# A change to a kernel

A Trainium2 kernel in raw Bass. Each change is traced through the code before it is run; then its result is given, and at the end why.

## The inputs

From the reference program:

~~~python
D_MODEL = 1024
BATCH = 1
SEQ = 128
DEPTH = 1
DEC_BATCH = 1
DEC_SEQ = 512
PAST_LEN = 128
GRID_W = 64
POS_BASE = 10000.0
N_DIR = 2
CONV_W = 4
LN_EPS = 1e-5
RMS_EPS = 1e-6
H_A = 4
DK_A = 128
DV_A = 128
QK_A = H_A * DK_A
W_A = H_A * DV_A
QKV_A = 2 * QK_A + W_A
CHUNK_A = 64
W_B = 512
NB_B = 4
BW_B = W_B // NB_B
LRU_C = 8.0
H_C = 4
DK_C = 128
DV_C = 128
QK_C = H_C * DK_C
W_C = H_C * DV_C
CHUNK_C = 64
N_GROUPS = 4
E_PER_GROUP = 8
N_EXPERTS = N_GROUPS * E_PER_GROUP
TOP_K = 2
D_EXPERT = 256
DN_ALPHA = (2 * DEPTH) ** 0.25
DN_BETA = (8 * DEPTH) ** -0.25
IN_SIZES = (QKV_A, W_B, W_A, N_DIR * H_A, N_DIR * H_A, W_B, QK_C, QK_C, W_C, W_C, N_DIR * H_C, N_DIR * H_C, 3 * D_MODEL)
N_IN = sum(IN_SIZES)
kernel_name = 'hybrid_bidir_deltanet_rglru_mlstm_hmoe_step'
~~~

The reference program's inputs, by name, type and shape:

~~~text
x_prompt: float32 [1, 128, 1024]
x_sample: float32 [1, 512, 1024]
state_delta: float32 [1, 1, 2, 4, 128, 128]
state_lru: float32 [1, 1, 2, 512]
state_mlstm_C: float32 [1, 1, 2, 4, 128, 128]
state_mlstm_n: float32 [1, 1, 2, 4, 128]
state_mlstm_m: float32 [1, 1, 2, 4]
c: float32 [1, 1024]
c_ctx: float32 [1024]
w_mod: float32 [1, 1024, 6144]
b_mod: float32 [1, 6144]
w_in: float32 [1, 1024, 8224]
conv_a: float32 [1, 4, 1536]
delta_a_log: float32 [1, 2, 4]
delta_dt_bias: float32 [1, 2, 4]
delta_norm: float32 [1, 128]
conv_b_w: float32 [1, 4, 512]
conv_b_b: float32 [1, 512]
lru_wa: float32 [1, 2, 4, 128, 128]
lru_ba: float32 [1, 2, 512]
lru_wx: float32 [1, 2, 4, 128, 128]
lru_bx: float32 [1, 2, 512]
lru_lambda: float32 [1, 2, 512]
mlstm_bi: float32 [1, 2, 4]
mlstm_bf: float32 [1, 2, 4]
mlstm_norm: float32 [1, 512]
w_pa: float32 [1, 512, 1024]
w_pb: float32 [1, 512, 1024]
w_pc: float32 [1, 512, 1024]
w_out: float32 [1, 1024, 1024]
ln1_g: float32 [1, 1024]
ln1_b: float32 [1, 1024]
ln2_g: float32 [1, 1024]
ln2_b: float32 [1, 1024]
w_rg: float32 [1, 1024, 4]
b_rg: float32 [1, 4]
w_re: float32 [1, 1024, 32]
b_re: float32 [1, 32]
w_e1: float32 [1, 32, 1024, 256]
w_e3: float32 [1, 32, 1024, 256]
w_e2: float32 [1, 32, 256, 1024]
~~~

## The kernel

This version passes the check below. Parts that the changes do not touch are left out, as marked.

~~~python
import math
import concourse.bass as bass
from concourse import mybir
F32 = mybir.dt.float32
I32 = mybir.dt.int32
ALU = mybir.AluOpType
ACT = mybir.ActivationFunctionType
AX = mybir.AxisListType.X
P = 128
D = 1024
KD = D // P
T_CTX, T_LAT = 128, 512
T = T_CTX + T_LAT
NT = T // P
H = 4
HD = 128
# ... lines 17 to 25 left out
C_ID, C_TRI, C_ONE, C_NEG, C_SU, C_IOTA, C_COL = 0, 128, 384, 512, 768, 896, 1536
# ... lines 27 to 43 left out
class Steps:
    def __init__(self, nc, name, labels):
        self.sem = nc.alloc_semaphore(name)
        self.at = {x: n + 1 for n, x in enumerate(labels)}
        self.n, self.count = 0, len(labels)
        assert len(self.at) == len(labels), name
    def step(self, *label):
        self.n += 1
        assert self.at[label] == self.n, (label, self.at[label], self.n)
        return self.sem
    def after(self, *label):
        return self.at[label]
# ... lines 56 to 60 left out
    def after(self, *label, turn):
        return (turn + 1) * self.count + self.at[label]
def program(nc, A, O, stop=99):
    cursor = [0]
    def sb(name, shape, dt=F32):
        n = 4
        for s in shape[1:]:
            n *= s
        off = cursor[0]
        cursor[0] = off + (n + 31) // 32 * 32
        assert cursor[0] <= 229344, (name, cursor[0])
        return nc.alloc_sbuf_tensor_at(name, list(shape), dt, offset=off)
    cursor[0] = (nc.sbuf_base + 63) // 64 * 64
    bank = [nc.alloc_psum_tensor(f"bank{i}", [P, 512], F32) for i in range(8)]
    def bc(ap, *shape):
        return ap.to_broadcast(list(shape))
    def heads(ap, n=HD):
        return ap.rearrange("p (h i) -> p h i", h=H)
    cst = sb("cst", [P, N_CONST])
    lev_off = cursor[0]
# ... lines 81 to 84 left out
    modc = sb("modc", [P, 48, 2])
    smg = sb("smg", [P, NT, 32])
# ... lines 87 to 92 left out
    ident = cst[:, C_ID:C_ID + P]
    tri = [cst[:, C_TRI + P * d:C_TRI + P * d + P] for d in range(2)]
    ones = cst[:, C_ONE:C_ONE + P]
    neg = [cst[:, C_NEG + P * d:C_NEG + P * d + P] for d in range(2)]
# ... lines 97 to 219 left out
                dve.wait_ge(vs.sem, vs.after("modc", 2 + q))
# ... lines 221 to 236 left out
                    pe.wait_ge(vs.sem, vs.after("modc", 2))
# ... lines 238 to 339 left out
    with nc.Block("proj1", no_gpsimd_drain=True) as block:
# ... lines 341 to 505 left out
        def _(dve):
# ... lines 507 to 513 left out
            dve.tensor_copy(smg[:], bank[6][:, 0:160].rearrange("p (t s) -> p t s", s=32)).then_inc(v1.step("sm", 0), 1)
            dve.wait_ge(v1.sem, v1.after("sm", 0))
            dve.tensor_tensor(spx[:, 0:40].rearrange("p (t s) -> p t s", s=8), smg[:, :, 8:16],
                              bc(row[:, R_DT:R_DT + 8].unsqueeze(1), P, NT, 8), ALU.add).then_inc(v1.step("sm", 1), 1)
            dve.tensor_tensor(spx[:, 40:80].rearrange("p (t s) -> p t s", s=8), smg[:, :, 24:32],
                              bc(row[:, R_BF:R_BF + 8].unsqueeze(1), P, NT, 8), ALU.add).then_inc(v1.step("sm", 2), 1)
            dve.tensor_tensor(smg[:, :, 16:24], smg[:, :, 16:24],
                              bc(row[:, R_BI:R_BI + 8].unsqueeze(1), P, NT, 8), ALU.add).then_inc(v1.step("sm", 3), 1)
# ... lines 522 to 528 left out
            dve.scalar_tensor_tensor(smg[:, :, 8:16], spx[:, 0:40].rearrange("p (t s) -> p t s", s=8), -1.0,
                                     bc(ea[:].unsqueeze(1), P, NT, 8), ALU.mult, ALU.mult).then_inc(v1.step("sm", 7), 1)
# ... lines 531 to 534 left out
            dve.tensor_scalar(smg[:, :, 0:8], smg[:, :, 0:8], 0.5, 0.5, ALU.mult, ALU.add).then_inc(v1.step("sm", 11), 1)
# ... lines 536 to 618 left out
            dve.tensor_scalar(modc[:, 32:40, :], modc[:, 32:40, :], 1.0, None, ALU.add).then_inc(v1.step("scale2", 0), 1)
# ... lines 620 to 627 left out
    KEYS, QUERIES = [4, 5, 6, 7], [0, 1, 2, 3]
# ... lines 629 to 644 left out
    u1_off = cursor[0]
# ... lines 646 to 651 left out
    cursor[0] = qc_off
    qc = sb("qc", [P, H, T])
    kc = nc.alloc_sbuf_tensor_at("kc", [P, H, T], F32, offset=base0 + 8 * CW * 4)
    HN = HD + 4
# ... lines 656 to 672 stand in the diff
    got_s = nc.alloc_semaphore("got_delta_state")
    got_n = nc.alloc_semaphore("got_n_blocks")
    n_sent = nc.alloc_semaphore("n_blocks_sent")
    x_sent = nc.alloc_semaphore("x_blocks_sent")
    got_d = [nc.alloc_semaphore(f"got_inverse{b}") for b in range(2)]
    got_z, got_o = nc.alloc_semaphore("got_z_block"), nc.alloc_semaphore("got_o_block")
    def tile_of(g, d):
        return g if d == 0 or g == 0 else NT - g
    def both(*names):
        return [(x, g, d) for g in range(NT) for x in names for d in range(2)]
    def pair(x, g):
        return [(x, g, 0), (x, g, 1)]
    DONE = [0, 2, 3, 1, 4]
    DENSE = [("q", j) for j in range(4)] + [("k", j) for j in range(4)] + [("v", t) for t in range(NT)] + [("z", j) for j in range(4)]
    pd = Steps(nc, "qkvz_tensor", DENSE)
    ad = Steps(nc, "qkvz_scalar", DENSE)
# ... lines 689 to 699 left out
    lp = [("gcs",), ("sum", KEYS[0]), ("grow",)] + [("sum", i) for i in KEYS[1:]] + [("kk", t) for t in range(NT)]
    lp += [("sum", i) for i in QUERIES] + [(x, t) for x in ("v", "k") for t in range(NT)]
    lp += [("f5", 0), ("x5", 0)] + pair("dT", 0) + [("f6", 0)] + pair("ks", 0) + [("x6", 0)]
    la = [("ln", i, j) for i in KEYS for j in range(2)] + [("rsqrt", i) for i in KEYS] + [("eg",)]
# ... lines 704 to 710 stand in the diff
    lv += [("x5", 0)] + pair("w", 0) + [("x6", 0)]
    for g in range(NT):
        more = g + 1 < NT
        lp += pair("qk", g) + pair("u", g) + ([("f5", g + 1)] if more else []) + pair("kdu", g) + ([("x5", g + 1)] if more else []) + pair("o", g)
        lp += pair("dT", g + 1) + [("f6", g + 1)] + pair("ks", g + 1) + [("x6", g + 1)] if more else []
        la += pair("egb", g) + pair("qdec", g) + pair("u", g) + ([("f5", g + 1)] + pair("vb", g + 1) + pair("kd", g + 1)
                                                                 + pair("dT", g + 1) + [("f6", g + 1)] if more else [])
        lv += pair("B", g) + pair("qd", g) + pair("qkm", g) + sil("a", g) + pair("s", g) + ([("x5", g + 1)] if more else []) + sil("b", g) + pair("o", g)
        lv += (pair("w", g + 1) + [("x6", g + 1)] if more else []) + sil("c", g)
    lp += [("og", 0)] + [("rms", t) for t in DONE] + [("og", 1), ("og", 2)] + [("kt", t) for t in range(NT)] + [("og", 3)]
    la += [("osq", t) for t in DONE] + [("oln", t) for t in DONE] + [("ors", t) for t in DONE] + [("og", j) for j in range(4)]
    lv += [x for t in DONE for x in (("on", t), ("oz", t))] + [("kt", t) for t in range(NT)]
    lg = [("d", 0, 0)] + [("dt", 0, d) for d in range(2)] + [("d", 0, 1), ("one",)] + [("dt", 1, d) for d in range(2)]
    for g in range(1, NT):
        lg += (pair("dt", g) if g > 1 else []) + pair("d", g)
    v3, a3 = Steps(nc, "delta_vector", lv), Steps(nc, "delta_scalar", la)
    p3, g3 = Steps(nc, "delta_tensor", lp), Steps(nc, "delta_gpsimd", lg)
# ... lines 728 to 736 left out
    with nc.Block("delta", no_gpsimd_drain=True) as block:
        @block.sync
        def _(sp):
            def load_decays(t):
                for d in range(2):
                    sp.dma_start(decays[t % 4][d][:], g_dram[d, t].partition_broadcast(P)).then_inc(got_g[t], 16)
            def reload_decays(g):
                for d in range(2):
                    if g:
# ... lines 746 to 752 stand in the diff
            for t in range(NT):
                sp.wait_ge(v3.sem, v3.after("N", t, 1))
                if t == 0:
# ... lines 756 to 772 left out
            def load_inverse(g):
# ... lines 774 to 777 left out
                for d in range(2):
                    t = tile_of(g, d)
                    for r in range(4):
                        b = slice(BS * r, BS * r + BS)
                        src = (x_dram if d else xt_dram)[d, t].rearrange("h r i j -> r i h j")[r]
                        sp.dma_start(heads(dt_[g % 2][d][:])[b, :, b], src).then_inc(got_d[g % 2], 16)
                    for r in ((1, 3) if d else (0, 2)):
                        b = slice(BS * r, BS * r + BS)
                        src = (xt_dram if d else x_dram)[d, t].rearrange("h r i j -> r i h j")[r]
                        sp.dma_start(heads(dd_[d][:])[b, :, b], src).then_inc(got_d[g % 2], 16)
# ... lines 788 to 808 left out
        def _(pe):
            def dense_units():
                for n, (kind, j) in enumerate(DENSE):
# ... lines 812 to 826 left out
                    for k in range(KD):
# ... lines 828 to 834 left out
                        if k == KD - 1:
                            mm.then_inc(pd.step(kind, j), 1)
# ... lines 837 to 841 left out
            def kt(t, h):
                return qkv[:, 4 + h, ctok(t)]
            def hd(t, h):
# ... lines 845 to 859 stand in the diff
            for t in range(NT):
                if t == 0:
                    fill("prep", 1)
                    pe.wait_ge(v3.sem, v3.after("norm", 7))
                if t >= 2:
                    pe.wait_ge(v3.sem, v3.after("N", t - 2, 1))
                for h in range(H):
                    mm = pe.matmul(hd(bank[4 + t % 2], h), kt(t, h), kt(t, h), start=True, stop=True)
# ... lines 868 to 956 left out
            for g in range(NT):
                more = g + 1 < NT
                for d in range(2):
# ... lines 960 to 964 left out
                    mm.then_inc(p3.step("qk", g, d), 1)
# ... lines 966 to 1011 left out
            def square_sum(t):
# ... lines 1013 to 1018 left out
                pe.matmul(r_bank(n % 2)[:, :], ones, osq[:, t, :], start=True, stop=True).then_inc(p3.step("rms", t), 1)
# ... lines 1020 to 1035 left out
        def _(act):
            def evac(*slot):
                for n in finished[slot]:
                    kind, j = DENSE[n]
                    lat, ctx = dense_banks(n)
                    act.wait_ge(pd.sem, pd.after(kind, j))
                    if kind == "z":
                        act.activation(yA[:, j, P:T], lat[:, :], ACT.Tanh, scale=0.5)
                        act.activation(yA[:, j, 0:P], ctx[:, 0:P], ACT.Tanh, scale=0.5).then_inc(ad.step(kind, j), 1)
                    elif kind == "v":
                        act.activation(vc_tm[:, j, :, 0:HD], heads(lat[:, :]), ACT.Copy).then_inc(ad.step(kind, j), 1)
                    else:
                        to, scale = (qc, 1.0) if kind == "q" else (kc, HD ** -0.5)
                        act.activation(to[:, j, P:T], lat[:, :], ACT.Copy, scale=scale)
                        act.activation(to[:, j, 0:P], ctx[:, 0:P], ACT.Copy, scale=scale).then_inc(ad.step(kind, j), 1)
            def hs(t, h):
                return t[:, P * h:P * h + P]
            def weigh(g):
# ... lines 1054 to 1063 left out
                for d in range(2):
# ... lines 1065 to 1067 left out
                    for h in range(H):
                        at = 80 + 20 * d + 4 * t + h
                        ins = act.activation(hs(kd_[d], h), hs(k_tm[:, t, :], h), ACT.Copy, scale=eg[:, at:at + 1])
# ... lines 1071 to 1076 left out
            def rsqrt(i):
                act.wait_ge(a3.sem, a3.after("ln", i, 1))
                act.activation(rs[i], rs[i], ACT.Exp, scale=-0.5).then_inc(a3.step("rsqrt", i), 1)
            for m, i in enumerate(KEYS):
                log_sums(m, i)
# ... lines 1082 to 1088 stand in the diff
                    a_ = decays[t % 4][d]
                    act.wait_ge(v3.sem, v3.after("A", t, d))
                    act.activation(a_[:], a_[:], ACT.Exp, scale=-1.0).then_inc(a3.step("dec", t, d), 1)
                if t < 4:
                    act.wait_ge(v3.sem, v3.after("norm", 7))
# ... lines 1094 to 1107 left out
            act.wait_ge(v3.sem, v3.after("norm", QUERIES[-1]))
# ... lines 1109 to 1126 left out
            for g in range(NT):
                more = g + 1 < NT
                for d in range(2):
                    act.wait_ge(v3.sem, v3.after("B", g, d))
                    act.activation(qd_[d][:], qd_[d][:], ACT.Exp).then_inc(a3.step("egb", g, d), 1)
                for d in range(2):
                    act.activation(qk_[d][:], qk_[d][:], ACT.Exp).then_inc(a3.step("qdec", g, d), 1)
# ... lines 1134 to 1155 left out
            for t in DONE:
                act.wait_ge(a3.sem, a3.after("oln", t))
                act.activation(orms[:, t, :], orms[:, t, :], ACT.Exp, scale=-0.5).then_inc(a3.step("ors", t), 1)
# ... lines 1159 to 1179 left out
                for d in range(2):
                    pool.memset(dd_[d][:], 0.0).then_inc(g3.step("d", g, d), 1)
        @block.vector
        def _(dve):
# ... lines 1184 to 1195 stand in the diff
            def norms(which):
                for i in which:
# ... lines 1198 to 1204 stand in the diff
                    if d == 0:
                        dve.wait_ge(got_g[t], 32)
                    for h in range(H):
# ... lines 1208 to 1214 stand in the diff
            dve.tensor_tensor(nbx[:, 40:80], nbx[:, 0:40], eg[:, 0:40], ALU.mult).then_inc(v3.step("nbe"), 1)
            norms(KEYS)
            for t in range(NT):
                if t + 1 < NT:
                    arg(t + 1)
                for d in range(2):
                    dve.wait_ge(p3.sem, p3.after("kk", t))
                    dve.wait_ge(a3.sem, a3.after("dec", t, d))
                    for h in range(H):
                        at = 20 * d + 4 * t + h
                        ins = dve.scalar_tensor_tensor(n_all[:, t, d, h, :], hs(bank[4 + t % 2], h), nbx[:, at:at + 1], hs(decays[t % 4][d], h),
# ... lines 1226 to 1267 left out
            def weighted(g):
                for d in range(2):
# ... lines 1270 to 1272 left out
                    for h in range(H):
                        at = 40 + 20 * d + 4 * t + h
                        ins = dve.scalar_tensor_tensor(hs(w_[d], h), hs(r_bank(d), h), nbx[:, at:at + 1], hs(w_[d], h), ALU.mult, ALU.add)
                    ins.then_inc(v3.step("w", g, d), 1)
            def silu_z(*slot):
                for n in finished[slot]:
                    kind, j = DENSE[n]
# ... lines 1280 to 1287 left out
            for g in range(NT):
# ... lines 1289 to 1299 left out
                for d in range(2):
                    dve.wait_ge(a3.sem, a3.after("egb", g, d))
                    dve.tensor_tensor(heads(qd_[d][:]), heads(qd_[d][:]), qkv[:, 0:4, ctok(tile_of(g, d))], ALU.mult).then_inc(v3.step("qd", g, d), 1)
                for d in range(2):
                    dve.wait_ge(a3.sem, a3.after("qdec", g, d))
                    dve.wait_ge(p3.sem, p3.after("qk", g, d))
# ... lines 1306 to 1309 left out
                for d in range(2):
                    t = tile_of(g, d)
                    dve.wait_ge(p3.sem, p3.after("kdu", g, d))
                    for h in range(H):
                        at = 40 + 8 * t + 4 * d + h
# ... lines 1315 to 1319 left out
                for d in range(2):
                    t = tile_of(g, d)
                    dve.wait_ge(p3.sem, p3.after("o", g, d))
                    if t in seen:
                        if (g, d) == (0, 1):
                            dve.wait_ge(v3.sem, v3.after("o", 0, 0))
                        dve.tensor_tensor(yC[:, :, tok(t)], yC[:, :, tok(t)], heads(o_bank(d)[:, :]), ALU.add).then_inc(v3.step("o", g, d), 1)
                    else:
                        dve.tensor_copy(yC[:, :, tok(t)], heads(o_bank(d)[:, :])).then_inc(v3.step("o", g, d), 1)
# ... lines 1329 to 1333 left out
            for t in DONE:
                dve.wait_ge(a3.sem, a3.after("ors", t))
                o_, z_ = yC[:, :, tok(t)], yA[:, :, tok(t)]
                dve.scalar_tensor_tensor(o_, o_, vec[:, V_DN:V_DN + 1], heads(orms[:, t, :]), ALU.mult, ALU.mult).then_inc(v3.step("on", t), 1)
                dve.wait_ge(v3.sem, v3.after("on", t))
# ... lines 1339 to 1355 left out
    am_, pt_, kw_ = (two(x) for x in ("ml_am", "ml_pt", "ml_kw"))
    t1_, c_ = ([sb(f"{x}{d}", [P, H, HN]) for d in range(2)] for x in ("ml_t1", "ml_c"))
    w_out = nc.alloc_sbuf_tensor_at("w_out", [P, KD, D], F32, offset=stage2_keep)
    cursor[0] = max(cursor[0], stage2_keep + KD * D * 4)
    stage5_keep = cursor[0]
    sm = two("ml_sm", 48)
# ... lines 1362 to 1369 stand in the diff
    mrt = sb("mrt", [64, P])
    sg = sb("sg", [P, 2, T])
    pr = sb("pr", [P, T])
    acc = sb("acc", [P, T])
    assert cursor[0] <= stage2_keep + 45248 and stage2_keep + 45248 + 6144 <= qc_off
    w_c = [nc.alloc_sbuf_tensor_at(f"w_c{i}", [P, KD + 4, P], F32, offset=o) for i, o in enumerate(
        (ring_off + 10240, qc_off, base0 + 8 * CW * 4))]
# ... lines 1377 to 1382 stand in the diff
    got_rows = nc.alloc_semaphore("got_mod_rows")
    mod_sent = nc.alloc_semaphore("mod_rows_sent")
    lv5 = both("amax", "am", "mloc", "M", "Mend", "e1", "e2", "e3", "e4", "mnew", "sub", "pm", "dsum",
               "t1", "c0", "t2", "c1", "nden", "den2", "den3", "rden", "h")
    lv5 = [y for x in lv5 for y in ([x, ("hsum",) + x[1:]] if x[0] == "h" and (x[1] > 2 or x[1:] == (0, 1)) else [x])]
# ... lines 1388 to 1396 stand in the diff
    p6 = Steps(nc, "mlstm_norm_tensor", [("t", t) for t in NORM_T])
    a6, g6 = Steps(nc, "mlstm_norm_scalar", [("sqrt",)]), Steps(nc, "mlstm_norm_gpsimd", [("og",)])
    p7 = Steps(nc, "merge_ab_tensor", [(x, i) for i in range(AB) for x in ("gate", "proj")])
    a7 = Steps(nc, "merge_ab_scalar", [("sg", i, x) for i in range(AB) for x in ("ctx", "lat")])
    v7 = Steps(nc, "merge_ab_vector", [x for i in range(AB) for x in [("ctx", i), ("lat", i)] + ([("sum", i)] if i % 2 else [])])
    p8c = Steps(nc, "merge_c_tensor", [("gate", 0)] + [x for j in range(KD) for x in ([("gate", j + 1)] if j + 1 < KD else []) + [("proj", j)]])
    a8c = Steps(nc, "merge_c_scalar", [("sg", j) for j in range(KD)])
    v8c = Steps(nc, "merge_c_vector", [(x, j) for j in range(KD) for x in ("pr", "sum")])
# ... lines 1405 to 1407 left out
    def qb(d):
        return bank[2 * d + 1]
    tiny = bank[4]
    def wide(d):
        return pb(d)[:, 0:3 * HN].rearrange("p (h i) -> p h i", i=HN)
    def fourth(d):
        return tiny[:, HN * d:HN * d + HN]
    def with_sum(d, h):
        return (wide(d)[:, h, :] if h < 3 else fourth(d))[:, 0:HD + 1]
    with nc.Block("mlstm", no_gpsimd_drain=True) as block:
        @block.sync
        def _(sp):
# ... lines 1420 to 1423 left out
            def load_c(j):
                if j == 2:
                    sp.wait_ge(p7.sem, p7.after("proj", AB - 1))
                elif j >= 3:
# ... lines 1428 to 1437 stand in the diff
                store(sp, heads(O["mc"][d]), c_[d][:, :, 0:HD])
                sp.wait_ge(v5.sem, v5.after("nout", d))
                store(sp, O["mn"][d], nst[d][:])
                store(sp, O["mm"][4 * d:4 * d + 4].rearrange("(a b) -> a b", a=1), mst[d][0:1, :])
            sp.wait_ge(stored, stores[0])
            for d in range(2):
# ... lines 1444 to 1449 stand in the diff
            load_c(0)
            load_c(1)
            sp.wait_ge(v6.sem, v6.after("y", NT - 1))
# ... lines 1453 to 1455 left out
            for r in range(4):
                m = 8 * ((r - 1) % 4)
                for c in range(2):
                    src = mrd.rearrange("(m c) p -> c m p", c=2)[c, m:m + 8, :]
                    sp.dma_start(rows[:, r, c, :].rearrange("p (m k) -> p m k", k=P), src.partition_broadcast(P)).then_inc(got_rows, 16)
# ... lines 1461 to 1467 left out
        def _(pe):
            def hd(t, h):
                return t[:, P * h:P * h + P]
# ... lines 1471 to 1481 left out
            def proj(i):
# ... lines 1483 to 1486 left out
                ctx = bank[7] if i < LOOP else tiny
                w, y = w_ab[i % 3], (yA, yB)[i % 2]
                for k in range(4):
                    pe.matmul(bank[6][:, :], w[:, KD + k, :], y[:, k, P:T], start=(k == 0), stop=(k == 3))
# ... lines 1491 to 1509 stand in the diff
                        pe.wait_ge(v5.sem, v5.after("c1", g - 1, d))
                    else:
                        pe.wait_ge(v5.sem, v5.after("mrt"))
                    for h in range(H):
                        mm = pe.matmul(hd(pb(d), h), qc[:, h, ts], kc[:, h, ts], start=True, stop=True)
                    mm.then_inc(p5.step("qk", g, d), 1)
                gate(2 * g)
                for d in range(2):
                    pe.wait_ge(v5.sem, v5.after("pm", g, d))
                    for h in range(H):
                        mm = pe.transpose(hd(qb(d), h), hd(am_[d], h), ident)
                    mm.then_inc(p5.step("pt", g, d), 1)
                proj(2 * g)
                for d in range(2):
# ... lines 1524 to 1530 stand in the diff
                    if g:
                        pe.wait_ge(v5.sem, v5.after("c1", g - 1, 1))
                    for h in range(H):
                        mm = pe.matmul(with_sum(d, h), qc[:, h, ts], c_[d][:, h, 0:HD + 1], start=True, stop=True)
                    mm.then_inc(p5.step("qc", g, d), 1)
                for d in range(2):
                    t = tile_of(g, d)
                    pe.wait_ge(a5.sem, a5.after("pt", g, d))
                    for h in range(H):
                        mm = pe.matmul(hd(qb(d), h), hd(pt_[d], h), vc_tm[:, t, h, 0:HD], start=True, stop=True)
                    mm.then_inc(p5.step("pv", g, d), 1)
                gate(2 * g + 1)
                for d in range(2):
                    t = tile_of(g, d)
                    pe.wait_ge(a5.sem, a5.after("kw", g, d))
# ... lines 1546 to 1548 left out
                    mm.then_inc(p5.step("cu", g, d), 1)
                proj(2 * g + 1)
            def norm_turn(t):
                pe.wait_ge(v6.sem, v6.after("norm", t))
                if t >= 4:
                    pe.wait_ge(v6.sem, v6.after("y", t - 4))
                else:
                    pe.wait_ge(v5.sem, v5.after("c1", NT - 1, 1))
                    pe.wait_ge(v5.sem, v5.after("t2", NT - 1, 1))
# ... lines 1558 to 1599 left out
        def _(act):
# ... lines 1601 to 1606 left out
            for g in range(NT):
                for d in range(2):
                    act.wait_ge(v5.sem, v5.after("e4", g, d))
                    act.activation(sm[d][:, X_E:X_E + 16], sm[d][:, X_E:X_E + 16], ACT.Exp).then_inc(a5.step("e", g, d), 1)
                for d in range(2):
                    act.wait_ge(v5.sem, v5.after("sub", g, d))
                    act.activation(am_[d][:], am_[d][:], ACT.Exp).then_inc(a5.step("pm", g, d), 1)
                squash(2 * g)
                for d in range(2):
                    act.wait_ge(p5.sem, p5.after("pt", g, d))
                    if g:
                        act.wait_ge(p5.sem, p5.after("pv", g - 1, d))
                    act.activation(pt_[d][:], qb(d)[:, :], ACT.Copy).then_inc(a5.step("pt", g, d), 1)
                for d in range(2):
                    act.wait_ge(a5.sem, a5.after("e", g, d))
                    if g:
                        act.wait_ge(p5.sem, p5.after("cu", g - 1, d))
# ... lines 1624 to 1626 left out
                    ins.then_inc(a5.step("kw", g, d), 1)
# ... lines 1628 to 1642 left out
        def _(dve):
            s4 = lambda d, x: sm[d][:, x:x + 4]
            mTk = lambda k: mT[k // 4][:, k % 4, :]
            def product(i):
                ctx = bank[7] if i < LOOP else tiny
# ... lines 1648 to 1656 left out
                    dve.tensor_tensor(mTk(i // 2), acc[:], pr[:], ALU.add).then_inc(v7.step("sum", i), 1)
            dve.tensor_scalar(modc[:, 16:24, :], modc[:, 16:24, :], 0.5, None, ALU.mult).then_inc(v5.step("half"), 1)
            dve.wait_ge(p5.sem, p5.after("pre"))
            dve.tensor_copy(mrt[:], bank[0][0:64, 0:P]).then_inc(v5.step("mrt"), 1)
# ... lines 1661 to 1671 stand in the diff
            def ftot(g, d):
                at = 40 + 8 * tile_of(g, d) + 4 * d
# ... lines 1674 to 1685 stand in the diff
                    dve.tensor_reduce(s4(d, X_MLOC), heads(am_[d][:]), AX, ALU.max).then_inc(v5.step("mloc", g, d), 1)
                for d in range(2):
                    dve.wait_ge(v5.sem, v5.after("mloc", g, d))
                    dve.tensor_tensor(s4(d, X_M), s4(d, X_MLOC), mst[d][:], ALU.max).then_inc(v5.step("M", g, d), 1)
                for d in range(2):
                    dve.tensor_tensor(s4(d, X_MEND), s4(d, X_AMAX), mst[d][:], ALU.max).then_inc(v5.step("Mend", g, d), 1)
                for d in range(2):
                    dve.wait_ge(v5.sem, v5.after("Mend", g, d))
                    dve.tensor_tensor(s4(d, E_WINT), mst[d][:], s4(d, X_M), ALU.subtract).then_inc(v5.step("e1", g, d), 1)
                for d in range(2):
                    dve.scalar_tensor_tensor(s4(d, E_EMT), fcol(g, d), -1.0, s4(d, X_M), ALU.mult,
                                             ALU.subtract).then_inc(v5.step("e2", g, d), 1)
                for d in range(2):
                    dve.tensor_tensor(s4(d, E_WTOK), aa[:, d, tile_of(g, d), :], s4(d, X_MEND), ALU.subtract).then_inc(v5.step("e3", g, d), 1)
                for d in range(2):
                    dve.tensor_tensor(s4(d, E_SINT), mst[d][:], s4(d, X_MEND), ALU.subtract).then_inc(v5.step("e4", g, d), 1)
                for d in range(2):
                    dve.wait_ge(v5.sem, v5.after("e4", g, d))
                    dve.tensor_tensor(mst[d][:], ftot(g, d), s4(d, X_MEND), ALU.add).then_inc(v5.step("mnew", g, d), 1)
                for d in range(2):
                    dve.tensor_tensor(heads(am_[d][:]), heads(am_[d][:]), bc(s4(d, X_M).unsqueeze(2), P, H, P),
                                      ALU.subtract).then_inc(v5.step("sub", g, d), 1)
                for d in range(2):
                    dve.wait_ge(a5.sem, a5.after("pm", g, d))
                    dve.wait_ge(p5.sem, p5.after("qk", g, d))
                    dve.tensor_tensor(am_[d][:], am_[d][:], pb(d)[:, :], ALU.mult).then_inc(v5.step("pm", g, d), 1)
                for d in range(2):
                    dve.wait_ge(v5.sem, v5.after("pm", g, d))
                    dve.tensor_reduce(s4(d, X_DEN), heads(am_[d][:]), AX, ALU.add).then_inc(v5.step("dsum", g, d), 1)
                product(2 * g)
                for d in range(2):
                    dve.wait_ge(p5.sem, p5.after("qc", g, d))
                    dve.wait_ge(a5.sem, a5.after("e", g, d))
                    dve.tensor_tensor(t1_[d][:, 0:3, 0:HD + 1], wide(d)[:, :, 0:HD + 1], bc(sm[d][:, E_WINT:E_WINT + 3].unsqueeze(2), P, 3, HD + 1), ALU.mult)
                dve.wait_ge(p5.sem, p5.after("qc", g, 1))
# ... lines 1721 to 1726 left out
                for d in range(2):
                    dve.wait_ge(p5.sem, p5.after("pv", g, d))
                    dve.wait_ge(v5.sem, v5.after("t1", g, d))
                    dve.tensor_tensor(t1_[d][:, :, 0:HD], t1_[d][:, :, 0:HD], heads(qb(d)[:, :]), ALU.add).then_inc(v5.step("t2", g, d), 1)
                for d in range(2):
                    dve.wait_ge(p5.sem, p5.after("cu", g, d))
                    dve.wait_ge(v5.sem, v5.after("c0", g, d))
                    dve.tensor_tensor(c_[d][:, 0:3, 0:HD + 1], c_[d][:, 0:3, 0:HD + 1], wide(d)[:, :, 0:HD + 1], ALU.add)
                dve.wait_ge(p5.sem, p5.after("cu", g, 1))
# ... lines 1736 to 1741 left out
                for d in range(2):
                    dve.tensor_tensor(s4(d, X_DEN), s4(d, X_DEN), t1_[d][:, :, HD], ALU.add).then_inc(v5.step("nden", g, d), 1)
                for d in range(2):
                    dve.wait_ge(v5.sem, v5.after("nden", g, d))
                    dve.scalar_tensor_tensor(s4(d, X_DEN), s4(d, X_DEN), -1.0, s4(d, X_DEN), ALU.mult, ALU.max).then_inc(v5.step("den2", g, d), 1)
                for d in range(2):
                    dve.wait_ge(v5.sem, v5.after("den2", g, d))
                    dve.tensor_tensor(s4(d, X_DEN), s4(d, X_DEN), s4(d, E_EMT), ALU.max).then_inc(v5.step("den3", g, d), 1)
                for d in range(2):
                    dve.wait_ge(v5.sem, v5.after("den3", g, d))
                    dve.reciprocal(s4(d, X_DEN), s4(d, X_DEN)).then_inc(v5.step("rden", g, d), 1)
                for d in range(2):
# ... lines 1754 to 1757 left out
                    dve.tensor_tensor(value if again else heads(h_f[:, t, :]), value, bc(s4(d, X_DEN).unsqueeze(2), P, H, HD), ALU.mult).then_inc(v5.step("h", g, d), 1)
                    if again:
                        dve.wait_ge(v5.sem, v5.after("h", g, d))
                        dve.tensor_tensor(heads(h_f[:, t, :]), heads(h_f[:, t, :]), value, ALU.add).then_inc(v5.step("hsum", g, d), 1)
# ... lines 1762 to 1777 left out
            def norm(t):
# ... lines 1779 to 1782 left out
                ins.then_inc(v6.step("norm", t), 1)
# ... lines 1784 to 1854 left out
    with nc.Block("out", no_gpsimd_drain=True) as block:
# ... lines 1856 to 1930 left out
        def _(dve):
            half = lambda f: slice(512 * f, 512 * f + 512)
# ... lines 1933 to 1951 left out
            def norm(t):
# ... lines 1953 to 2072 left out
    with nc.Block("route", no_gpsimd_drain=True) as block:
# ... lines 2074 to 2116 left out
        def _(dve):
# ... lines 2118 to 2211 left out
            dve.tensor_tensor(more[:, 2, :], more[:, 1, :], more[:, 0, :], ALU.subtract).then_inc(v9.step("before"), 1)
# ... lines 2213 to 2240 left out
            both = cst[:, C_TOK1:C_TOK1 + 16].rearrange("p (k t) -> p k t", k=2)[:, :, 0:NT]
# ... lines 2242 to 2285 left out
    on = lambda units, n: units > 2 * (n - NP)
# ... lines 2287 to 2364 left out
    def pe_units(pe):
# ... lines 2366 to 2402 left out
        def ffn2(n, halves=4):
# ... lines 2404 to 2409 left out
            for f in range(2):
                for k in range(2):
                    for hs, w in parts(n):
                        at = D * k + 512 * f
# ... lines 2414 to 2598 left out
    with nc.Block("final", no_gpsimd_drain=True) as block:
# ... lines 2600 to 2628 left out
        def _(dve):
# ... lines 2630 to 2640 left out
            def norm(t):
# ... lines 2642 to 2656 left out
def host_layout(i):
# ... lines 2658 to 2669 left out
    at = {0: 1536, 1: 2576, 2: 0, 3: 512, 4: 1024, 5: 3088, 6: 3600, 7: 4112, 8: 2048, 9: 4624}
# ... lines 2671 to 2724 left out
    A = {n: nc.dram_tensor(f"in_{n}", s, mybir.dt.from_np(d), kind="ExternalInput").ap() for n, (s, d) in shapes.items()}
# ... lines 2726 to 2741 left out
~~~

## The check

Each version is built for the chip and then run in the instruction-level simulator with its race detector on. The run must end, and the outputs must be finite and agree with the reference within bounds. A version can fail by a data race, a semaphore race, a deadlock, NaN or inf, wrong values, a read of memory that it has not written, or a refusal by the build. The simulator fills memory that was never written with NaN and refuses most reads of bytes that still belong to an earlier tile. The race detector takes semaphore waits and drains, with what follows from them, as order. Queue order serves between TensorE's matmuls and transposes, except in the row-tile case below; on another engine it does not order a compute instruction's write after an earlier compute instruction's read, whatever the distance. It also counts as data races, when nothing orders them, two engines on one PSUM bank and 32-partition quadrant, reads included; two matmuls from different row tiles of one tiling mode into one bank and quadrant; and two Pool instructions in which different Q7 cores both read or both write the same 16 partitions, the cores being counted from each operand's start partition. A wait on an engine's compute instruction covers its earlier compute instructions. Most reads of SBUF or PSUM bytes last written under another tensor's name are refused, padding included.

## Change 1, to the kernel above

~~~diff
--- before.py
+++ after.py
@@ -656,17 +656,20 @@
     vc_tm = nc.alloc_sbuf_tensor_at("vc_tm", [P, NT, H, HN], F32, offset=base0 - 4096 * 4)
     s_ = [nc.alloc_sbuf_tensor_at(f"dl_s{d}", [P, H * HD], F32, offset=lev_off + 2048 * d) for d in range(2)]
     dd_ = [nc.alloc_sbuf_tensor_at(f"dl_d{d}", [P, H * HD], F32, offset=(lev_off + 4096, ring_hole + 2048)[d]) for d in range(2)]
-    gx = nc.alloc_sbuf_tensor_at("dl_gx", [P, 120], F32, offset=lev_off + 6144)
-    eg = nc.alloc_sbuf_tensor_at("dl_eg", [P, 120], F32, offset=lev_off + 6656)
+    gx = nc.alloc_sbuf_tensor_at("dl_gx", [P, 160], F32, offset=lev_off + 6144)
+    eg = nc.alloc_sbuf_tensor_at("dl_eg", [P, 120], F32, offset=lev_off + 6784)
     u_ = [nc.alloc_sbuf_tensor_at(f"dl_u{d}", [P, H * HD], F32, offset=(ring_hole, u1_off)[d]) for d in range(2)]
     og = nc.alloc_sbuf_tensor_at("og", [P, H, T], F32, offset=base0)
     kc_tm = nc.alloc_sbuf_tensor_at("kc_tm", [P, NT, H * HD], F32, offset=stage1_keep)
     n_dram = nc.dram_tensor("delta_n_blocks", (NT, 2, H, 4, BS, BS), F32, kind="Internal").ap()
     x_dram = nc.dram_tensor("delta_x_blocks", (2, NT, H, 4, BS, BS), F32, kind="Internal").ap()
     xt_dram = nc.dram_tensor("delta_xt_blocks", (2, NT, H, 4, BS, BS), F32, kind="Internal").ap()
-    grow = nc.alloc_sbuf_tensor_at("dl_grow", [2 * NT * H, P], F32, offset=lev_off + 7136)
+    grow = nc.alloc_sbuf_tensor_at("dl_grow", [4 * NT * H, P], F32, offset=u1_off + 576)
+    fc = nc.alloc_sbuf_tensor_at("ml_fc", [P, 80], F32, offset=lev_off + 7264)
+    aa = gx[:, 0:40].rearrange("p (d t h) -> p d t h", d=2, h=H)
     decays = (w_, qk_, qd_, kd_)
-    g_dram = nc.dram_tensor("delta_decay_rows", (2, NT, H * P), F32, kind="Internal").ap()
+    row_dram = nc.dram_tensor("decay_and_gate_rows", (2, 2, NT, H * P), F32, kind="Internal").ap()
+    a_dram, g_dram = row_dram[0], row_dram[1]
     rows_sent = nc.alloc_semaphore("decay_rows_sent")
     got_g = [nc.alloc_semaphore(f"got_decay_rows{t}") for t in range(NT)]
     got_r = [nc.alloc_semaphore(f"got_decays_again{d}") for d in range(2)]
@@ -704,7 +707,7 @@
     la += [x for t in range(NT) for x in pair("dec", t) + ([("square", t)] if t < 4 else [])] + [("gl", 0), ("gl", 1)]
     la += [("ln", i, j) for i in QUERIES for j in range(2)] + [("rsqrt", i) for i in QUERIES] + [(x, t) for x in ("v", "k") for t in range(NT)]
     la += pair("vb", 0) + pair("kd", 0) + [("f5", 0)] + pair("dT", 0) + [("f6", 0)]
-    lv = [("gcs",), ("diff", 0), ("diff", 1), ("nb", 0), ("nb", 1), ("grow",)] + pair("A", 0) + [("nbe",)] + [("norm", i) for i in KEYS]
+    lv = [("gcs",), ("fc",), ("a", 0), ("a", 1), ("diff", 0), ("diff", 1), ("nb", 0), ("nb", 1), ("grow",)] + pair("A", 0) + [("nbe",)] + [("norm", i) for i in KEYS]
     lv += [x for t in range(NT) for x in (pair("A", t + 1) if t + 1 < NT else []) + pair("N", t)]
     lv += [("gl", 0), ("gl", 1), ("gl", 2), ("turn",)] + [(x, i) for i in range(1, BS - 1) for x in ("m", "c")] + [("one",), ("xt",)]
     lv += [("norm", i) for i in QUERIES] + [("z", 0), ("z", 1)]
@@ -746,7 +749,7 @@
                         sp.wait_ge(p3.sem, p3.after("kdu", g - 1, d))
                     sp.dma_start(qd_[d][:], g_dram[d, tile_of(g, d)].partition_broadcast(P)).then_inc(got_r[d], 16)
             sp.wait_ge(v3.sem, v3.after("grow"))
-            sp.dma_start(g_dram.rearrange("d t (h p) -> (d t h) p", p=P), grow[:]).then_inc(rows_sent, 16)
+            sp.dma_start(row_dram.rearrange("x d t (h p) -> (x d t h) p", p=P), grow[:]).then_inc(rows_sent, 16)
             sp.wait_ge(rows_sent, 16)
             for t in range(4):
                 load_decays(t)
@@ -845,15 +848,17 @@
                 return t[:, P * h:P * h + P]
             for d in range(2):
                 pe.matmul(bank[7][:, 20 * d:20 * d + 20], tri[d], smg[:, :, 8 + 4 * d:12 + 4 * d], start=True, stop=True)
-            pe.matmul(bank[7][:, 40:80], ones, smg[:, :, 8:16], start=True, stop=True).then_inc(p3.step("gcs"), 1)
+                pe.matmul(bank[7][:, 80 + 20 * d:100 + 20 * d], tri[d], smg[:, :, 24 + 4 * d:28 + 4 * d], start=True, stop=True)
+            pe.matmul(bank[7][:, 40:80], ones, smg[:, :, 8:16], start=True, stop=True)
+            pe.matmul(bank[7][:, 120:160], ones, smg[:, :, 24:32], start=True, stop=True).then_inc(p3.step("gcs"), 1)
             def square_sums(m, i):
                 for j in range(2):
                     mm = pe.matmul(bank[4 + 2 * (m % 2) + j][:, 0:HC], ones, rs[i][:, HC * j:HC * j + HC], start=True, stop=True)
                 mm.then_inc(p3.step("sum", i), 1)
             for m, i in enumerate(KEYS):
                 if m == 1:
-                    pe.wait_ge(v3.sem, v3.after("gcs"))
-                    pe.transpose(bank[3][0:2 * NT * H, 0:P], gx[:, 0:2 * NT * H], ident).then_inc(p3.step("grow"), 1)
+                    pe.wait_ge(v3.sem, v3.after("a", 1))
+                    pe.transpose(bank[3][0:4 * NT * H, 0:P], gx[:, 0:4 * NT * H], ident).then_inc(p3.step("grow"), 1)
                 if m >= 2:
                     pe.wait_ge(a3.sem, a3.after("ln", KEYS[m - 2], 1))
                 square_sums(m, i)
@@ -1082,7 +1087,7 @@
             for i in KEYS:
                 rsqrt(i)
             act.wait_ge(v3.sem, v3.after("diff", 1))
-            act.activation(eg[:], gx[:], ACT.Exp).then_inc(a3.step("eg"), 1)
+            act.activation(eg[:], gx[:, 40:160], ACT.Exp).then_inc(a3.step("eg"), 1)
             evac("prep", 1)
             for t in range(NT):
                 for d in range(2):
@@ -1184,12 +1189,16 @@
             def hs(t, h):
                 return t[:, P * h:P * h + P]
             dve.wait_ge(p3.sem, p3.after("gcs"))
-            dve.tensor_copy(gx[:, 0:80], bank[7][:, 0:80]).then_inc(v3.step("gcs"), 1)
-            dve.wait_ge(v3.sem, v3.after("gcs"))
+            dve.tensor_copy(gx[:, 40:120], bank[7][:, 0:80]).then_inc(v3.step("gcs"), 1)
+            dve.tensor_copy(fc[:], bank[7][:, 80:160]).then_inc(v3.step("fc"), 1)
+            dve.wait_ge(v3.sem, v3.after("fc"))
             for d in range(2):
-                dve.tensor_tensor(gx[:, 80 + 20 * d:100 + 20 * d].rearrange("p (t h) -> p t h", h=H),
-                                  gx[:, 40:80].rearrange("p (t e) -> p t e", e=8)[:, :, 4 * d:4 * d + 4],
-                                  gx[:, 20 * d:20 * d + 20].rearrange("p (t h) -> p t h", h=H), ALU.subtract).then_inc(v3.step("diff", d), 1)
+                dve.tensor_tensor(aa[:, d, :, :], smg[:, :, 16 + 4 * d:20 + 4 * d], fc[:, 20 * d:20 * d + 20].rearrange("p (t h) -> p t h", h=H),
+                                  ALU.subtract).then_inc(v3.step("a", d), 1)
+            for d in range(2):
+                dve.tensor_tensor(gx[:, 120 + 20 * d:140 + 20 * d].rearrange("p (t h) -> p t h", h=H),
+                                  gx[:, 80:120].rearrange("p (t e) -> p t e", e=8)[:, :, 4 * d:4 * d + 4],
+                                  gx[:, 40 + 20 * d:60 + 20 * d].rearrange("p (t h) -> p t h", h=H), ALU.subtract).then_inc(v3.step("diff", d), 1)
             for d in range(2):
                 dve.tensor_scalar(nbx[:, 20 * d:20 * d + 20].rearrange("p (t h) -> p t h", h=H), smg[:, :, 4 * d:4 * d + 4], -1.0, None,
                                   ALU.mult).then_inc(v3.step("nb", d), 1)
@@ -1198,7 +1207,7 @@
                     dve.wait_ge(a3.sem, a3.after("rsqrt", i))
                     dve.tensor_tensor(qkv[:, i, :], qkv[:, i, :], rs[i], ALU.mult).then_inc(v3.step("norm", i), 1)
             def gcol(t, d, h):
-                at = 20 * d + 4 * t + h
+                at = 40 + 20 * d + 4 * t + h
                 return gx[:, at:at + 1]
             def arg(t):
                 for d in range(2):
@@ -1208,7 +1217,7 @@
                         ins = dve.scalar_tensor_tensor(hs(decays[t % 4][d], h), hs(decays[t % 4][d], h), gcol(t, d, h), neg[d], ALU.subtract, ALU.subtract)
                     ins.then_inc(v3.step("A", t, d), 1)
             dve.wait_ge(p3.sem, p3.after("grow"))
-            dve.tensor_copy(grow[:], bank[3][0:2 * NT * H, 0:P]).then_inc(v3.step("grow"), 1)
+            dve.tensor_copy(grow[:], bank[3][0:4 * NT * H, 0:P]).then_inc(v3.step("grow"), 1)
             arg(0)
             dve.wait_ge(a3.sem, a3.after("eg"))
             dve.wait_ge(v3.sem, v3.after("nb", 1))
@@ -1362,8 +1371,6 @@
     nst, mst = two("ml_n", 4), two("ml_m", 4)
     X_AMAX, X_MLOC, X_M, X_MEND, X_E, X_DEN, X_NDEN = 4, 8, 12, 16, 20, 36, 40
     E_WINT, E_EMT, E_WTOK, E_SINT = 20, 24, 28, 32
-    fc = sb("ml_fc", [P, 80])
-    aa = sb("ml_a", [P, 2, NT, 4])
     st6 = sb("st6", [P, NT * H, 6])
     mv6 = sb("mv6", [P, NT, H, 2])
     rs6 = sb("rs6", [P, NT, H])
@@ -1377,6 +1384,7 @@
     rows = nc.alloc_sbuf_tensor_at("rows", [P, 4, 2, D], F32, offset=rows_off)
     mrd = nc.dram_tensor("mod_rows", (64, P), F32, kind="Internal").ap()
     got_c = nc.alloc_semaphore("got_mlstm_state")
+    got_a = [nc.alloc_semaphore(f"got_gate_rows{d}") for d in range(2)]
     got_ab = [nc.alloc_semaphore(f"got_ab{i}") for i in range(3)]
     got_wc = [nc.alloc_semaphore(f"got_c{i}") for i in range(3)]
     got_wo = nc.alloc_semaphore("got_w_out")
@@ -1388,9 +1396,9 @@
     at = lv5.index(("c1", 0, 1)) + 1
     lv5[at:at] = [("nout", 0), ("nout", 1)]
     tile1 = [i for i, x in enumerate(lv5) if len(x) == 3 and x[1] == 1][0]
-    v5 = Steps(nc, "mlstm_vector", [("half",), ("mrt",), ("z", 0), ("z", 2), ("z", 3), ("z", 5), ("fc",), ("a", 0), ("a", 1)]
+    v5 = Steps(nc, "mlstm_vector", [("half",), ("mrt",), ("z", 0), ("z", 2), ("z", 3), ("z", 5)]
                + lv5[:tile1] + [("init", 0), ("init", 1), ("init", 2), ("init", 3)] + lv5[tile1:])
-    a5, p5 = Steps(nc, "mlstm_scalar", both("e", "pm", "pt", "kw")), Steps(nc, "mlstm_tensor", [("pre",)] + both("arow", "qk", "pt", "qc", "pv", "cu"))
+    a5, p5 = Steps(nc, "mlstm_scalar", both("e", "pm", "pt", "kw")), Steps(nc, "mlstm_tensor", [("pre",)] + both("qk", "pt", "qc", "pv", "cu"))
     NORM_T = range(NT)
     v6 = Steps(nc, "mlstm_norm_vector", [("stat", t, h) for t in NORM_T for h in range(H)] + [("mv", t, h) for t in NORM_T for h in range(H)]
                + [("rec",)] + [("norm", t) for t in NORM_T] + [("y", t) for t in NORM_T])
@@ -1428,10 +1436,17 @@
                     sp.wait_ge(p8c.sem, p8c.after("proj", j - 3))
                 x = (j + 1) % 3
                 sp.dma_start(w_c[x][:].rearrange("p k m -> p (k m)"), A["merge"][j][:, 2 * W_BR:3 * W_BR]).then_inc(got_wc[x], 16)
+            def load_gates(g):
+                for d in range(2):
+                    if g:
+                        sp.wait_ge(p5.sem, p5.after("pt", g - 1, d))
+                    sp.dma_start(am_[d][:], a_dram[d, tile_of(g, d)].partition_broadcast(P)).then_inc(got_a[d], 16)
+            load_gates(0)
             for i in range(3):
                 load_ab(i)
             sp.wait_ge(v5.sem, v5.after("mrt"))
             sp.dma_start(mrd, mrt[:]).then_inc(mod_sent, 16)
+            load_gates(1)
             load_ab(3)
             for d in range(2):
                 sp.wait_ge(v5.sem, v5.after("c1", 0, d))
@@ -1444,6 +1459,8 @@
                 sp.dma_start(c_[d][:, :, 0:HD], heads(A["s_mc"][d])).then_inc(got_c, 16)
             sp.wait_ge(got_c, 32)
             for i in range(4, AB):
+                if i % 2 and i // 2 < NT:
+                    load_gates(i // 2)
                 load_ab(i)
             for d in range(2):
                 sp.wait_ge(p5.sem, p5.after("qc", NT - 1, d))
@@ -1491,19 +1508,8 @@
                     mm = pe.matmul(ctx[:, 0:P], w[:, KD + k, :], y[:, k, 0:P], start=(k == 0), stop=(k == 3))
                 mm.then_inc(p7.step("proj", i), 1)
             pe.wait_ge(v5.sem, v5.after("half"))
-            pe.transpose(bank[0][0:64, 0:P], modc[:, 16:48, :].rearrange("p m c -> p (m c)"), ident)
-            for d in range(2):
-                pe.matmul(tiny[:, 20 * d:20 * d + 20], tri[d], smg[:, :, 24 + 4 * d:28 + 4 * d], start=True, stop=True)
-            pe.matmul(tiny[:, 40:80], ones, smg[:, :, 24:32], start=True, stop=True).then_inc(p5.step("pre"), 1)
+            pe.transpose(bank[0][0:64, 0:P], modc[:, 16:48, :].rearrange("p m c -> p (m c)"), ident).then_inc(p5.step("pre"), 1)
             for g in range(NT):
-                for d in range(2):
-                    if g:
-                        pe.wait_ge(v5.sem, v5.after("t2", g - 1, d))
-                    else:
-                        pe.wait_ge(v5.sem, v5.after("a", d))
-                    for h in range(H):
-                        mm = pe.matmul(hd(qb(d), h), bc(aa[:, d, tile_of(g, d), h:h + 1], P, P), ident, start=True, stop=True)
-                    mm.then_inc(p5.step("arow", g, d), 1)
                 for d in range(2):
                     ts = tok(tile_of(g, d))
                     if g:
@@ -1524,7 +1530,6 @@
                     ts = tok(tile_of(g, d))
                     if g == 0:
                         pe.wait_ge(v5.sem, v5.after("z", 5))
-                        pe.wait_ge(v5.sem, v5.after("fc"))
                     elif g == 1:
                         pe.wait_ge(got_c, 32)
                         pe.wait_ge(v5.sem, v5.after("init", 3))
@@ -1661,11 +1666,6 @@
             for d in range(2):
                 dve.memset(c_[d][:], 0.0).then_inc(v5.step("z", 3 * d), 1)
                 dve.memset(mst[d][:], 0.0).then_inc(v5.step("z", 3 * d + 2), 1)
-            dve.tensor_copy(fc[:], tiny[:, 0:80]).then_inc(v5.step("fc"), 1)
-            dve.wait_ge(v5.sem, v5.after("fc"))
-            for d in range(2):
-                dve.tensor_tensor(aa[:, d, :, :], smg[:, :, 16 + 4 * d:20 + 4 * d], fc[:, 20 * d:20 * d + 20].rearrange("p (t h) -> p t h", h=H),
-                                  ALU.subtract).then_inc(v5.step("a", d), 1)
             def fcol(g, d):
                 at = 20 * d + 4 * tile_of(g, d)
                 return fc[:, at:at + 4]
@@ -1674,12 +1674,11 @@
                 return fc[:, at:at + 4]
             for g in range(NT):
                 for d in range(2):
-                    dve.wait_ge(p5.sem, p5.after("arow", g, d))
-                    dve.tensor_reduce(s4(d, X_AMAX), heads(qb(d)[:, :]), AX, ALU.max).then_inc(v5.step("amax", g, d), 1)
-                for d in range(2):
-                    if g:
-                        dve.wait_ge(p5.sem, p5.after("pt", g - 1, d))
-                    dve.tensor_tensor(heads(am_[d][:]), heads(qb(d)[:, :]), bc(neg[d].unsqueeze(1), P, H, P),
+                    dve.wait_ge(got_a[d], 16 * (g + 1))
+                    dve.tensor_reduce(s4(d, X_AMAX), heads(am_[d][:]), AX, ALU.max).then_inc(v5.step("amax", g, d), 1)
+                for d in range(2):
+                    dve.wait_ge(v5.sem, v5.after("amax", g, d))
+                    dve.tensor_tensor(heads(am_[d][:]), heads(am_[d][:]), bc(neg[d].unsqueeze(1), P, H, P),
                                       ALU.add).then_inc(v5.step("am", g, d), 1)
                 for d in range(2):
                     dve.wait_ge(v5.sem, v5.after("am", g, d))
~~~

### Trace

1. The diff, in order.
 - Layout: `gx` grows to 160 columns and `eg` moves to lev_off+6784. `grow` becomes 80 partitions at u1_off+576. `fc` sits at lev_off+7264, and `aa` is a view of `gx[:, 0:40]`. `row_dram` is split into `a_dram` and `g_dram`.
 - `lv` gains `fc`, `a 0` and `a 1` after `gcs`.
 - The SP store of `grow` targets all of `row_dram`.
 - PE in "delta": three more matmuls into bank[7] columns 80:160. The transpose into bank[3] covers 80 columns and waits for `("a", 1)`.
 - ACT: `eg` reads `gx[:, 40:160]`.
 - DVE in "delta": `fc` copy, `aa` subtraction, `diff` and `gcol` shifted by 40, `grow` copy of 80 rows.
 - "mlstm": `fc` and `aa` leave the `sb` list, and `got_a[0..1]` is new. `arow`, `fc`, `a` and their waits go. SP gains `load_gates`, a DMA into `am_`. `amax` and `am` now read `am_` in place of `qb`.

2. Bytes near lev_off. `gx` covers 6144 to 6784, `eg` adds 480 to reach 7264, and `fc` adds 320 to reach 7584. The old `grow` ended at 7136+512 = 7648, so the new end lies inside the old one. Whether a later tensor covers these bytes during "mlstm" depends on left-out lines. `aa` keeps the name `dl_gx`, so name checks on it see one tensor. The removed `sb` calls only lower the cursor, by 480 bytes.

3. Does `grow` collide with `u_[1]`? It covers u1_off+576 to +1088 inside a 2048-byte `u_[1]`. The row store is followed by `sp.wait_ge(rows_sent, 16)`, then `load_decays`, then DVE's `dve.wait_ge(got_g[t], 32)`. The steps that build the `N` and later products come behind that. The first writer of `u_[1]` is left out; the label order puts `u` in the group loop, far behind the row loads.

4. Bank[7] in "delta". Each matmul has `start=True, stop=True` on its own columns. The Trainium skill's PSUM page says `first_mm` clears bits over the bank and not data, so the earlier columns survive. DVE reads the bank twice, as `gcs` and `fc`. `square_sums` for m=1 writes banks 6 and 7. PE waits just before that for `("a", 1)`, which lies behind `fc` in v3, so both reads have ended.

5. Index check. Column 20d+4t+h of `gx` holds the gate value and 40+20d+4t+h the cumulative sum. The totals are at 80:120 and the differences at 120:160. The transpose gives rows in (x d t h) order, as the store names them: 2·2·5·4 = 80. `eg` taken from 40:160 keeps its old numbering, 0:40 sums, 40:80 totals, 80:120 differences, so uses such as `at = 80 + 20 * d + 4 * t + h` stay right. The values agree.

6. Step counts in "delta". The code order is gcs, fc, a0, a1, diff0, diff1, nb0, nb1, grow, which equals `lv`. The wait on `fc` is value 2, so `gcs` is behind it. ACT waits on `("diff", 1)` before reading `gx[:, 40:160]`. Both SBUF inputs of the `a` subtraction start at partition 0. No mismatch appears.

7. Removed waits in "mlstm". `arow` carried waits on `t2(g-1, d)` before PE rewrote `qb(d)`. The next PE write of `qb(d)` is `pt(g, d)`, which waits for `v5.after("pm", g, d)`; in `lv5` that comes later than every `t2(g-1, ·)`. The removed `fc` wait guarded `tiny`, which no longer receives those sums. The wait on `pt(g-1, d)` before `am` moves to SP inside `load_gates`.

8. Can SP stall for ever? `load_gates(0)` has no wait, then come `load_ab(0..2)` and the `mrt` store. `load_gates(1)` waits for `pt(0, d)`, which comes after gate(0), whose weights were requested earlier. `load_ab(3)` follows, and gate(3) belongs to g=1. The c-state reload waits for `c1(0, d)`, which comes with g=0. At i=5 `load_gates(2)` waits for `pt(1, d)`, after the reload has been issued. No cycle is visible in the printed lines.

9. `got_a[d]`: one DMA per turn, waited as `16 * (g + 1)`. Turn g+1's DMA is issued after `pt(g, d)`, which follows DVE's wait for turn g. So each semaphore has one DMA outstanding at a time, and the thresholds are unambiguous.

10. Who reads `am_[d]` in turn 0, and is the overwrite for turn 1 behind all of them? DVE writes it at `pm(0, d)`. There are then two readers: PE's `pt(0, d)` transpose, and DVE's `dve.tensor_reduce(s4(d, X_DEN), heads(am_[d][:]), AX, ALU.add).then_inc(v5.step("dsum", g, d), 1)`. `load_gates(1)` waits only with `sp.wait_ge(p5.sem, p5.after("pt", g - 1, d))`.

11. Does `pt(0, 0)` imply `dsum(0, 0)`? PE waits for `v5.after("pm", g, d)`. The DVE order is pm(0,0), pm(0,1), dsum(0,0), dsum(0,1), so the value awaited for pm(0,0) is two below dsum(0,0). `gate(0)` comes earlier in the PE queue; its body is left out, but the printed waits of the "mlstm" loop name no `dsum`. SP itself has so far waited only for `v5.after("mrt")`, which is earlier still. For d=1, `pt(0, 1)` follows pm(0,1), and dsum(0,1) stands after that.

12. So the DMA write of 128 partitions × 512 floats into `am_[0]` has no order against DVE's `dsum(0, 0)` read of the same bytes. The same holds at turn 2: SP's latest v5 wait is `c1(0, 1)`, while the read at risk is `dsum(1, d)`. Turns 3 and 4 repeat the pattern if AB reaches 7 and 9. Before the change the rewriting engine was DVE itself, at `am`, after intervening v5 waits; the move to a DMA queue dropped that chain.

13. The remaining reads of `am_` are covered. `mloc` and `sub` precede `pm`. ACT's `pm` exponential is waited for by DVE before its multiply. The in-place `am` waits for `amax`. The DRAM rows were confirmed by `rows_sent` on SP in "delta".

14. Weighing. The layout, indices and step counts hold in the printed lines. The uncovered pair is `load_gates(1)` writing `am_[d]` against `dsum(0, d)` reading it. It lacks an order on every schedule, so the race detector should report it before any value is compared. Wrong denominators could follow on an unlucky timing, but rank behind. The forecast is a data race in SBUF.

Verdict before the run: it fails with a data race (chance of passing: 6 in 100).

### Result

The version failed with a data race.

~~~text
RaceCondition: Single-core race (core 0)
WRITE(ml_am0_3803) without proper synchronization with prior op READ(ml_am0_3803) which is DVE instruction #619, but this WRITE is only synchronized with DVE instructions through #617. The current op is SDMA packets on HWDGE queue of SP (qSPDynamicHW) engines 0,1,2,3,4,5,6,7,8,9,10,11,12,13,14,15 (#162 on engine 0).
Prior Instruction I-5170 : DVE TensorReduce wait:S[mlstm_vector]>=29 out=[dt.float32@ml_sm0_3814_set+36:[[48, 128], [1, 4]]] in=[dt.float32@ml_am0_3803_set:[[512, 128], [128, 4], [1, 128]]] op=AluOpType.add axis=AxisListType.X  update:S[mlstm_vector]++1
Current Instruction I-3841 :  SP DMACopy wait:S[mlstm_tensor]>=4 out=[dt.float32@ml_am0_3803_set:[[512, 128], [1, 512]]] in=[dt.float32@decay_and_gate_rows_set+512:[[0, 128], [1, 512]]] queue=qSPDynamicHW mode=Copy oob_is_err=True cce_op=AluOpType.bypass single_packet=False ant_dge_precooked=True  update:S[got_gate_rows0]+=16
~~~

## Trying a fix

Steps 10 to 12 found this fault. The SP copy's `mlstm_tensor` >= 4 is `pt(0, 0)`, behind `pm(0, 0)` at `mlstm_vector` 29. The race is with `dsum(0, 0)`, step 31, DVE #619; SP is ordered only through #617. `load_gates` must await both readers, `pt` and `dsum`, in every turn.

~~~diff
--- before.py
+++ after.py
@@ -1441,4 +1441,5 @@
                     if g:
                         sp.wait_ge(p5.sem, p5.after("pt", g - 1, d))
+                        sp.wait_ge(v5.sem, v5.after("dsum", g - 1, d))
                     sp.dma_start(am_[d][:], a_dram[d, tile_of(g, d)].partition_broadcast(P)).then_inc(got_a[d], 16)
             load_gates(0)
~~~

Each reload of `am_[d]` now follows PE's transpose and DVE's sum, and the wait on `dsum` covers the earlier vector steps. No step count or space total changes. A deadlock is unlikely: `dsum(g - 1, d)` needs only gate rows, weights and state that SP has requested before the wait. The remaining risk is a fault that the race hid, such as a left-out tensor over the moved `fc` or `aa`. Chance of passing: 85 in 100.

The patched version passed the check.

The run confirms the added `dsum` wait on the simulator; the patched version was not run on a chip. The patch cures the fault and keeps the change whole. It gives up the overlap of a gate-row reload, and of the SP work queued behind it, with the sum over the old tile. The forecast's remark on weights requested in time rests partly on the left-out body of `load_ab`; the run met no deadlock.

## Why change 1 failed

The rule comes from the check: a wait on an engine's compute instruction covers its earlier compute instructions, not later ones.

In the passing kernel DVE itself rewrote `am_`, after waiting for `arow(g, d)`, before which PE waited for `t2(g - 1, d)`, later in v5 than the sum.

A chip is exposed too: the Trainium skill's page "Trainium Architecture — The Big Picture" calls unsynchronised concurrent access to one memory a real hazard. Whether the DMA's bytes would actually overtake the read there is not run.

The trace in hindsight. The forecast before the first run was right, and steps 10 to 12 decided it.

Two details of step 12 are false. The first: "SP's latest v5 wait is `c1(0, 1)`". The printed `sp.wait_ge(v5.sem, v5.after("nout", d))` follows, and `lv5[at:at]` puts `nout` behind `c1(0, 1)`, so the latest printed one is `nout(1)`. It still precedes `dsum(1, d)`, so the conclusion holds. The second: turns 3 and 4 repeat the pattern "if AB reaches 7 and 9". The loop is `for i in range(4, AB)`, so `i` takes the values 7 and 9 only if `AB` is at least 8 and 10.

Step 3 rested on left-out lines for `u_[1]`, and step 2 left open what covers `fc` and `aa` later. The pass of the patched version settles both for the simulator, as well as the deadlock question of step 8. No second fault showed.

To carry over. When a buffer's rewrite moves from a compute engine to a DMA, list every reader of the old contents and check that the DMA's waits cover each of them. A wait on one reader (here PE's `pt`) carries only what is ordered before that reader, through its own waits and those earlier in its queue (`pm`), not a later reader (`dsum`) on another engine.
